# Block-doubling inversion in the delta-rule `invert`: update only the half of the columns that each level changes, with both products in one PSUM tile

A Trainium2 kernel in Tile, reviewed for correctness before it was run.

## The reference

~~~python
import math
import jax, jax.numpy as jnp
from jax import lax
import numpy as np
D_MODEL = 1024
BATCH = 1
SEQ = 1024
DEPTH = 1
D_MIX = D_MODEL
CONV_WIDTH = D_MIX // 2
CONV_GROUPS = 8
CONV_K = 3
DN_WIDTH = D_MIX - CONV_WIDTH
DN_HEADS = 4
DN_HEAD_DIM = DN_WIDTH // DN_HEADS
DN_CONV_K = 4
DN_CHUNK = 64
IN_COLS = 3 * CONV_WIDTH + 4 * DN_WIDTH + 2 * DN_HEADS
MEM_LEN = 256
X_HEADS = 4
X_HEAD_DIM = D_MODEL // X_HEADS
PEER_HEADS = 8
PEER_KEYS = 128
PEER_EXPERTS = PEER_KEYS * PEER_KEYS
PEER_TOPK = 16
PEER_QDIM = 128
PEER_HALF = PEER_QDIM // 2
PEER_BLOCK = 128
EPS = 1e-6
kernel_name = "hybrid_conv_deltanet_peer_layer"
def rms_norm(x, gain, eps=EPS):
    xf = x.astype(jnp.float32)
    y = xf * lax.rsqrt(jnp.mean(xf * xf, axis=-1, keepdims=True) + eps)
    return (y * gain.astype(jnp.float32)).astype(x.dtype)
def l2_normalize(t, eps=EPS):
    tf = t.astype(jnp.float32)
    return tf * lax.rsqrt(jnp.sum(tf * tf, axis=-1, keepdims=True) + eps)
def causal_depthwise_conv(x, w):
    k = w.shape[0]
    return lax.conv_general_dilated(
        x, w[:, None, :].astype(x.dtype), window_strides=(1,), padding=[(k - 1, 0)],
        dimension_numbers=("NWC", "WIO", "NWC"), feature_group_count=x.shape[-1])
def chunk_gated_delta_rule(q, k, v, g, beta):
    f32 = jnp.float32
    bsz, seq, nh, dk = q.shape
    dv = v.shape[-1]
    nc = seq // DN_CHUNK
    def to_chunks(t):
        t = t.astype(f32).reshape(bsz, nc, DN_CHUNK, nh, *t.shape[3:])
        return jnp.moveaxis(t, 3, 1)
    q = to_chunks(q) * (dk ** -0.5)
    k = to_chunks(k)
    v = to_chunks(v)
    beta = to_chunks(beta)
    g = jnp.cumsum(to_chunks(g), axis=-1)
    causal = jnp.tril(jnp.ones((DN_CHUNK, DN_CHUNK), dtype=bool))
    strict = jnp.tril(jnp.ones((DN_CHUNK, DN_CHUNK), dtype=bool), -1)
    diff = g[..., :, None] - g[..., None, :]
    decay = jnp.where(causal, jnp.exp(jnp.where(causal, diff, 0.0)), 0.0)
    k_beta = k * beta[..., None]
    v_beta = v * beta[..., None]
    a = jnp.where(strict, jnp.einsum("bhnid,bhnjd->bhnij", k_beta, k) * decay, 0.0)
    eye = jnp.eye(DN_CHUNK, dtype=f32)
    t_mat = lax.linalg.triangular_solve(a + eye, jnp.broadcast_to(eye, a.shape),
                                        left_side=True, lower=True, unit_diagonal=True)
    u = jnp.einsum("bhnij,bhnjd->bhnid", t_mat, v_beta)
    w = jnp.einsum("bhnij,bhnjd->bhnid", t_mat, k_beta * jnp.exp(g)[..., None])
    intra = jnp.einsum("bhnid,bhnjd->bhnij", q, k) * decay
    q_dec = q * jnp.exp(g)[..., None]
    k_dec = k * jnp.exp(g[..., -1:] - g)[..., None]
    g_last = jnp.exp(g[..., -1])
    xs = tuple(jnp.moveaxis(t, 2, 0) for t in (q_dec, k_dec, u, w, intra, g_last))
    def step(state, inp):
        q_c, k_c, u_c, w_c, a_c, gl = inp
        v_new = u_c - jnp.einsum("bhcd,bhde->bhce", w_c, state)
        o = jnp.einsum("bhcd,bhde->bhce", q_c, state) + jnp.einsum("bhij,bhje->bhie", a_c, v_new)
        state = state * gl[..., None, None] + jnp.einsum("bhcd,bhce->bhde", k_c, v_new)
        return state, o
    s0 = jnp.zeros((bsz, nh, dk, dv), f32)
    _, o = lax.scan(step, s0, xs)
    return o.transpose(1, 0, 3, 2, 4).reshape(bsz, seq, nh, dv)
def hybrid_mixer(xn, w_in, conv_w, dn_conv_w, dn_a_log, dn_dt_bias, dn_norm, w_out):
    bsz, seq, _ = xn.shape
    proj = xn @ w_in
    o1 = CONV_WIDTH
    o2 = 2 * CONV_WIDTH
    o3 = 3 * CONV_WIDTH
    o4 = o3 + 3 * DN_WIDTH
    o5 = o4 + DN_WIDTH
    o6 = o5 + DN_HEADS
    b_gate, c_gate, h_conv, qkv, z, beta_logit, a_logit = jnp.split(
        proj, [o1, o2, o3, o4, o5, o6], axis=-1)
    y_conv = b_gate * causal_depthwise_conv(c_gate * h_conv, conv_w)
    qkv = jax.nn.silu(causal_depthwise_conv(qkv, dn_conv_w))
    q, k, v = jnp.split(qkv, 3, axis=-1)
    hs = (bsz, seq, DN_HEADS, DN_HEAD_DIM)
    q = l2_normalize(q.reshape(hs))
    k = l2_normalize(k.reshape(hs))
    v = v.reshape(hs)
    beta = jax.nn.sigmoid(beta_logit.astype(jnp.float32))
    g = -jnp.exp(dn_a_log.astype(jnp.float32)) * jax.nn.softplus(
        a_logit.astype(jnp.float32) + dn_dt_bias.astype(jnp.float32))
    o = chunk_gated_delta_rule(q, k, v, g, beta)
    o = rms_norm(o, dn_norm) * jax.nn.silu(z.reshape(hs).astype(jnp.float32))
    y_dn = o.reshape(bsz, seq, DN_WIDTH).astype(xn.dtype)
    return jnp.concatenate([y_conv, y_dn], axis=-1) @ w_out
def memory_cross_attention(xn, mem_n, w_q, w_kv, w_o):
    bsz, seq, _ = xn.shape
    q = (xn @ w_q).reshape(bsz, seq, X_HEADS, X_HEAD_DIM)
    kv = (mem_n @ w_kv).reshape(bsz, mem_n.shape[1], 2, X_HEADS, X_HEAD_DIM)
    k, v = kv[:, :, 0], kv[:, :, 1]
    s = jnp.einsum("bshd,bmhd->bhsm", q, k).astype(jnp.float32) * (X_HEAD_DIM ** -0.5)
    p = jax.nn.softmax(s, axis=-1).astype(xn.dtype)
    o = jnp.einsum("bhsm,bmhd->bshd", p, v).reshape(bsz, seq, D_MODEL)
    return o @ w_o
def peer_ffn(xn, w_query, sub_keys, expert_u, expert_v):
    bsz, seq, d = xn.shape
    q = (xn @ w_query).reshape(bsz, seq, PEER_HEADS, 2, PEER_HALF)
    scores = jnp.einsum("bshpd,hpnd->bshpn", q, sub_keys).astype(jnp.float32)
    s_top, i_top = lax.top_k(scores, PEER_TOPK)
    cand = (s_top[..., 0, :, None] + s_top[..., 1, None, :]).reshape(
        bsz, seq, PEER_HEADS, PEER_TOPK * PEER_TOPK)
    cand_idx = (i_top[..., 0, :, None] * PEER_KEYS + i_top[..., 1, None, :]).reshape(
        bsz, seq, PEER_HEADS, PEER_TOPK * PEER_TOPK)
    best, pos = lax.top_k(cand, PEER_TOPK)
    idx = jnp.take_along_axis(cand_idx, pos, axis=-1)
    gates = jax.nn.softmax(best, axis=-1).astype(xn.dtype)
    n_blk = (bsz * seq) // PEER_BLOCK
    sel = PEER_HEADS * PEER_TOPK
    xb = xn.reshape(n_blk, PEER_BLOCK, d)
    ib = idx.reshape(n_blk, PEER_BLOCK, sel)
    gb = gates.reshape(n_blk, PEER_BLOCK, sel)
    def block(args):
        xt, it, gt = args
        u = expert_u[it]
        v = expert_v[it]
        act = jax.nn.gelu(jnp.einsum("td,ted->te", xt, u), approximate=False)
        return jnp.einsum("te,ted->td", gt * act, v)
    y = lax.map(block, (xb, ib, gb))
    return y.reshape(bsz, seq, d)
def setup_inputs(seed: int = 0) -> dict:
    key = jax.random.key(seed)
    ks = iter(jax.random.split(key, 32))
    f32 = jnp.float32
    L = DEPTH
    def nrm(shape, scale):
        return jax.random.normal(next(ks), shape, f32) * scale
    def gain(shape):
        return 1.0 + 0.02 * jax.random.normal(next(ks), shape, f32)
    x = nrm((BATCH, SEQ, D_MODEL), 1.0)
    mem = nrm((BATCH, MEM_LEN, D_MODEL), 1.0)
    norm_mix = gain((L, D_MODEL))
    w_in = nrm((L, D_MODEL, IN_COLS), D_MODEL ** -0.5)
    conv_w = nrm((L, CONV_K, CONV_WIDTH), CONV_K ** -0.5)
    dn_conv_w = nrm((L, DN_CONV_K, 3 * DN_WIDTH), DN_CONV_K ** -0.5)
    dn_a_log = jnp.log(jax.random.uniform(next(ks), (L, DN_HEADS), f32, 1.0, 16.0))
    dt = jnp.exp(jax.random.uniform(next(ks), (L, DN_HEADS), f32,
                                    math.log(1e-3), math.log(1e-1)))
    dn_dt_bias = dt + jnp.log(-jnp.expm1(-dt))
    dn_norm = gain((L, DN_HEAD_DIM))
    w_out = nrm((L, D_MIX, D_MODEL), D_MIX ** -0.5)
    norm_x = gain((L, D_MODEL))
    norm_mem = gain((L, D_MODEL))
    w_xq = nrm((L, D_MODEL, D_MODEL), D_MODEL ** -0.5)
    w_xkv = nrm((L, D_MODEL, 2 * D_MODEL), D_MODEL ** -0.5)
    w_xo = nrm((L, D_MODEL, D_MODEL), D_MODEL ** -0.5)
    norm_ffn = gain((L, D_MODEL))
    w_pq = nrm((L, D_MODEL, PEER_HEADS * PEER_QDIM), D_MODEL ** -0.5)
    peer_keys = nrm((L, PEER_HEADS, 2, PEER_KEYS, PEER_HALF), PEER_HALF ** -0.5)
    expert_u = nrm((L, PEER_EXPERTS, D_MODEL), D_MODEL ** -0.5)
    expert_v = nrm((L, PEER_EXPERTS, D_MODEL), PEER_TOPK ** -0.5)
    norm_final = gain((D_MODEL,))
    return {"x": x, "mem": mem, "norm_mix": norm_mix, "w_in": w_in, "conv_w": conv_w,
            "dn_conv_w": dn_conv_w, "dn_a_log": dn_a_log, "dn_dt_bias": dn_dt_bias,
            "dn_norm": dn_norm, "w_out": w_out, "norm_x": norm_x, "norm_mem": norm_mem,
            "w_xq": w_xq, "w_xkv": w_xkv, "w_xo": w_xo, "norm_ffn": norm_ffn,
            "w_pq": w_pq, "peer_keys": peer_keys, "expert_u": expert_u,
            "expert_v": expert_v, "norm_final": norm_final}
def reference(x, mem, norm_mix, w_in, conv_w, dn_conv_w, dn_a_log, dn_dt_bias, dn_norm,
              w_out, norm_x, norm_mem, w_xq, w_xkv, w_xo, norm_ffn, w_pq, peer_keys,
              expert_u, expert_v, norm_final):
    h = x
    for layer in range(DEPTH):
        h = h + hybrid_mixer(rms_norm(h, norm_mix[layer]), w_in[layer], conv_w[layer],
                             dn_conv_w[layer], dn_a_log[layer], dn_dt_bias[layer],
                             dn_norm[layer], w_out[layer])
        h = h + memory_cross_attention(rms_norm(h, norm_x[layer]),
                                       rms_norm(mem, norm_mem[layer]),
                                       w_xq[layer], w_xkv[layer], w_xo[layer])
        h = h + peer_ffn(rms_norm(h, norm_ffn[layer]), w_pq[layer], peer_keys[layer],
                         expert_u[layer], expert_v[layer])
    return rms_norm(h, norm_final)
_drawn_inputs = setup_inputs
def setup_inputs(seed=0):
    import zlib
    import numpy as np
    out = dict(_drawn_inputs(seed))
    spreads = {}
    factors = {'dn_norm': 5.282, 'norm_x': 8.0, 'norm_mem': 8.0, 'norm_ffn': 30.584, 'norm_final': 8.725}
    for name, (base, spread) in spreads.items():
        noise = np.random.default_rng([zlib.crc32(name.encode()), seed]).standard_normal(out[name].shape)
        drawn = base * np.exp(spread * noise) if base else spread * noise
        out[name] = __import__('jax').numpy.asarray(drawn.astype(out[name].dtype))
    for name, factor in factors.items():
        out[name] = (out[name] * factor).astype(out[name].dtype)
    return out
~~~

## The kernel before

This version passed the check below.

Parts that the change does not touch are left out, as marked.

~~~python
from contextlib import ExitStack
import numpy as np
import concourse.bass as bass
import concourse.bacc as bacc
import concourse.tile as tile
from concourse import mybir
from concourse.bass_utils import run_bass_kernel_spmd
F32 = mybir.dt.float32
F32R = mybir.dt.float32r
BF16 = mybir.dt.bfloat16
F16 = mybir.dt.float16
I32 = mybir.dt.int32
U16 = mybir.dt.uint16
AF = mybir.ActivationFunctionType
OP = mybir.AluOpType
AX = mybir.AxisListType
PSUM = bass.MemoryType.PSUM
P = 128
SEQ = 1024
D = 1024
KD = D // P
T = 512
NB = T // P
NCHUNK = SEQ // T
NH = 4
MEM = 256
PH = 8
TOPK = 16
NSLOT = PH * TOPK
NEXP = 16384
EPS = 1e-6
GSCALE = 16384.0
NEG = -1.0e30
LOWEST = -3.0e38
CAND = [16, 8, 5, 4, 3, 2, 2, 2] + [1] * 8
CSTART = [sum(CAND[:r]) for r in range(16)]
NCAND = sum(CAND)
NSLIP, CLOSE, PACE = 4, 3, 517
# ... lines 39 to 41 left out
NSHORT, NRAW, NHI, NLO, NG, LU, LV, VD = 6, 3, 2, 2, 6, 1, 1, 194
# ... lines 43 to 64 left out
CONST_ORDER = ["ident", "triu"]
MASK_ORDER = ["cneg", "lv", "steps", "slide", "iota"]
def merge(*gens):
    done = [0] * len(gens)
    live = [True] * len(gens)
    while any(live):
        j = min((i for i in range(len(gens)) if live[i]), key=lambda i: done[i] / gens[i][1])
# ... lines 72 to 91 left out
def _body(ctx, tc, I, out, dbg, front_only):
# ... lines 93 to 97 left out
    cp = ctx.enter_context(tc.tile_pool(name="cp", bufs=1))
    wp = ctx.enter_context(tc.tile_pool(name="wp", bufs=2))
    qp = ctx.enter_context(tc.tile_pool(name="qp", bufs=12))
    dp = ctx.enter_context(tc.tile_pool(name="dp", bufs=NSHORT))
    sp = ctx.enter_context(tc.tile_pool(name="sp", bufs=2))
    gp = ctx.enter_context(tc.tile_pool(name="gp", bufs=NG))
    pp = ctx.enter_context(tc.tile_pool(name="pp", bufs=4, space=PSUM))
    dr = ctx.enter_context(tc.tile_pool(name="dr", bufs=1, space=bass.MemoryType.DRAM))
# ... lines 106 to 108 left out
    def unit():
        return qp.tile([P, 4, T], F32, name="unit")
    def short():
        return dp.tile([P, T + 4], F32, name="d_s")
    def slip():
        return dp.tile([P, T], F32, name="t_s", bufs=NSLIP)
    banks = {"n": 0, "both": True}
    def psum():
        banks["n"] += 1
        return pp.tile([P, T], F32, name="ps" if banks["n"] % 2 or not banks["both"] else "po")
    def sums():
        return pp.tile([P, T], F32, name="po")
# ... lines 121 to 128 left out
    call = cp.tile([P, ncol], F32, name="call")
# ... lines 130 to 138 left out
    masks = cp.tile([P, nm], BF16, name="masks")
# ... lines 140 to 144 left out
    iota2 = cp.tile([P, P, 2], F16, name="iota2")
    nc.vector.tensor_copy(iota2, masks[:, 8 * P + 288:][:, :, None].to_broadcast([P, P, 2]))
    identb = cp.tile([P, P], BF16, name="identb")
    nc.vector.tensor_copy(identb, ident)
    ones1 = cp.tile([P, 1], F32, name="ones1")
    nc.vector.memset(ones1, 1.0)
    cols = cp.tile([P, 33], F32, name="cols")
    nc.sync.dma_start(cols, I["gcols"])
    g_mix, g_x, g_mem, g_ffn = (cols[:, 8 * i:8 * i + 8] for i in range(4))
    dnh = cp.tile([P, 1], F32, name="dnh")
    tsc(dnh, cols[:, 32:33], 0.5, None, op0=OP.mult)
    cw = cp.tile([P, 4, 3], F32, name="cw")
    nc.sync.dma_start(cw, I["conv_w"])
    dw = cp.tile([P, 12, 4], F32, name="dw")
    nc.sync.dma_start(dw, I["dn_conv_w"])
    hd = cp.tile([P, 2, NH], F32, name="hd")
    nc.sync.dma_start(hd, I["heads"].partition_broadcast(P))
    nea = cp.tile([P, NH], F32, name="nea")
    act(nea, hd[:, 0], AF.Exp)
    tsc(nea, nea, -1.0, None, op0=OP.mult)
    state = [cp.tile([P, NH, P], F32, name=f"state{i}") for i in range(2)]
    nc.vector.memset(state[0], 0.0)
    halo_c = cp.tile([P, 4, 2], F32, name="halo_c")
    nc.vector.memset(halo_c, 0.0)
    halo_q = cp.tile([P, 12, 3], F32, name="halo_q")
    nc.vector.memset(halo_q, 0.0)
    wba = cp.tile([P, KD, 8], F32, name="wba")
    nc.sync.dma_start(wba, I["w_ba"])
    wba_hi = cp.tile([P, KD, 8], F32R, name="wba_hi")
    act(wba_hi, wba, AF.Copy)
    wba_lo = cp.tile([P, KD, 8], F32R, name="wba_lo")
    tt(wba_lo, wba, wba_hi.bitcast(F32), op=OP.subtract)
    kmd = dr.tile([4, P, 2, MEM], F32, name="kmd")
    vmd = dr.tile([4, P, 2, 256], F32, name="vmd")
    hd2 = dr.tile([SEQ, D], F32, name="hd2")
    xnd = dr.tile([SEQ, D], F32, name="xnd")
    yd = dr.tile([SEQ, D], F32, name="yd")
    gd = dr.tile([T // 32, P, P, 32], F32, name="gd")
    def rsqrt(dst, ss, scale, eps, tag=""):
        n = list(dst.shape)
        x = sp.tile(n, F32, name="rs_x", tag=f"rs_x{n[1:]}{tag}")
        y = sp.tile(n, F32, name="rs_y", tag=f"rs_y{n[1:]}{tag}")
        t = sp.tile(n, F32, name="rs_t", tag=f"rs_t{n[1:]}{tag}", bufs=1)
# ... lines 188 to 194 left out
    def load_w(src):
        raw = wp.tile([P, D], F32, name="wraw", bufs=NRAW)
        nc.sync.dma_start(raw if len(src.shape) == 2 else raw.rearrange("p (a c) -> p a c", a=2), src)
        hi = wp.tile([P, D], F32R, name="whi", bufs=NHI)
        act(hi, raw, AF.Copy)
        lo = wp.tile([P, D], F32R, name="wlo", bufs=NLO)
        tt(lo, raw, hi.bitcast(F32), op=OP.subtract)
        return hi, lo
    def mm3(ps, lh, ll, rh, rl, first, last, open_=False):
# ... lines 204 to 210 left out
    def normalise(blocks):
        ss = sp.tile([P, NB], F32, name="ssn")
        rstd = sp.tile([P, NB], F32, name="rstdn")
# ... lines 214 to 231 left out
    def to_channels(xhi, xlo, blocks, gain):
        nt = len(blocks) * P
        for k in range(KD):
            ps = psum()
            for b, x in enumerate(blocks):
                nc.tensor.transpose(ps[:, b * P:(b + 1) * P], x[:, k * P:(k + 1) * P], ident)
            if gain is None:
                act(xhi[:, k, :nt], ps[:, :nt], AF.Copy)
                tt(xlo[:, k, :nt], ps[:, :nt], xhi[:, k, :nt].bitcast(F32), op=OP.subtract)
            else:
                act(xhi[:, k, :nt], ps[:, :nt], AF.Copy, scale=gain[:, k:k + 1])
                stt(xlo[:, k, :nt], ps[:, :nt], gain[:, k:k + 1], xhi[:, k, :nt].bitcast(F32),
                    op0=OP.mult, op1=OP.subtract)
    def proj_ct(src, x, nt):
        xhi, xlo = x
        ps = psum()
        hi, lo = load_w(src)
        for k in range(KD):
# ... lines 250 to 254 left out
    def proj_tok(wsrc, lhs, nblk, consume):
        for half in range(2):
            pss = [psum() for b in range(nblk)]
            for k in range(KD):
                cs = slice(half * 512, (half + 1) * 512)
# ... lines 260 to 269 left out
    def split_proj(wsrc, units, hv):
        nt = len(hv) * P
        xhi, xlo = split_parts(nt)
        for k in range(KD):
            src = units[k // 4][:, k % 4]
            act(xhi[:, k], src, AF.Copy)
            tt(xlo[:, k], src, xhi[:, k].bitcast(F32), op=OP.subtract)
        yield
        def put(b, half, ps):
# ... lines 279 to 281 left out
    def memory():
        xhi, xlo = split_parts(MEM)
        mb = [gp.tile([P, D], F32, name="g") for _ in range(2)]
# ... lines 285 to 303 left out
    class Chunk:
        def __init__(self, b0, nb):
            self.b0, self.nb, self.t0, self.T = b0, nb, b0 * P, nb * P
        def half(self):
            if self.T == T:
                return unit()
            if not getattr(self, "spare", None):
                u = unit().rearrange("p a t -> p (a t)")
                self.spare = [u[:, i * 2 * T:(i + 1) * 2 * T].rearrange("p (a t) -> p a t", a=4) for i in (1, 0)]
            return self.spare.pop()
        def small(self, name, lead=1, last=NH):
            f = sp.tile([P, lead * NB * last], F32, name=name)[:, :lead * self.nb * last]
            if lead == 1:
                return f.rearrange("p (b h) -> p b h", h=last)
            return f.rearrange("p (i b h) -> p i b h", i=lead, h=last)
    dsh = [P, NH, P]
    def ps4():
        return psum().rearrange("p (h i) -> p h i", h=NH)
    def inproj(c):
        t0, NB, T = c.t0, c.nb, c.T
        hshape = [P, NB, NH]
        xb = rows(NB)
        for b in range(NB):
            nc.sync.dma_start(xb[b], I["x"][t0 + b * P:t0 + (b + 1) * P])
        rstd = normalise(xb)
        for b in range(NB):
            tsc(xb[b], xb[b], rstd[:, b:b + 1], None, op0=OP.mult)
        x = split_parts(T)
        xhi, xlo = x
        to_channels(xhi, xlo, xb, g_mix)
        yield
        psl = psum()
        for b in range(NB):
            bs = slice(b * P, (b + 1) * P)
            for k in range(KD):
                mm3(psl[:, 8 * b:8 * b + 8], xhi[:, k, bs], xlo[:, k, bs], wba_hi[:, k], wba_lo[:, k],
                    k == 0, k == KD - 1)
        lg = c.small("lg", 1, 8)
        nc.vector.tensor_copy(lg.rearrange("p b c -> p (b c)"), psl[:, :8 * NB])
        beta = c.small("beta")
        act(beta, lg[:, :, 0:4], AF.Tanh, scale=0.5)
        tsc(beta, beta, 0.5, 0.5, op0=OP.mult, op1=OP.add)
        u = c.small("sp_u")
        tt(u, lg[:, :, 4:8], hd[:, 1][:, None, :].to_broadcast(hshape), op=OP.add)
        e = c.small("sp_e")
        stt(e, u, -1.0, u, op0=OP.mult, op1=OP.max)
        act(e, e, AF.Exp, scale=-1.0)
        w1 = c.small("sp_w")
        tsc(w1, e, 1.0, None, op0=OP.add)
        rw = c.small("sp_r")
        nc.vector.reciprocal(rw, w1)
        lw = c.small("sp_l")
        act(lw, w1, AF.Ln)
        stt(w1, w1, -1.0, e, op0=OP.add, op1=OP.subtract)
        tt(w1, w1, rw, op=OP.mult)
        tt(lw, lw, w1, op=OP.subtract)
        stt(u, u, 0.0, lw, op0=OP.max, op1=OP.add)
        graw = c.small("graw")
        tt(graw, u, nea[:, None, :].to_broadcast(hshape), op=OP.mult)
        yield
        qkv = []
        for i in (1, 0, 2):
            dst_u = c.half()
            qkv.append(dst_u)
            for h in range(NH):
                j = 4 * i + h
                ps = yield from proj_ct(I["w_in"][12 + j], x, T)
                raw = short()[:, :T + 3]
                nc.vector.tensor_copy(raw[:, 0:3], halo_q[:, j])
                act(raw[:, 3:T + 3], ps, AF.Copy)
                nc.vector.tensor_copy(halo_q[:, j], raw[:, T:T + 3])
                a = dst_u[:, h]
                act(a, raw[:, 0:T], AF.Copy, scale=dw[:, j, 0:1])
                for k in range(1, 4):
                    stt(a, raw[:, k:T + k], dw[:, j, k:k + 1], a, op0=OP.mult, op1=OP.add)
                th = raw[:, 0:T]
                act(th, a, AF.Tanh, scale=0.5)
                stt(a, th, 1.0, a, op0=OP.add, op1=OP.mult)
                yield
        kT, qT, vT = qkv
        pn = psum()
        for i, src in ((0, qT), (1, kT)):
            for h in range(NH):
                sq = short()[:, :T]
                act(sq, src[:, h], AF.Square)
                for b in range(NB):
                    col = (i * NB + b) * NH + h
                    nc.tensor.matmul(pn[:, col:col + 1], sq[:, b * P:(b + 1) * P], ones1,
                                     start=True, stop=True)
        rqk = c.small("rqk", 2)
        rsqrt(rqk.rearrange("p i b h -> p (i b h)"), pn[:, :2 * NB * NH], 1.0, 4 * EPS)
        rq, rk = rqk[:, 0], rqk[:, 1]
        yield
        pg = psum()
        g2 = graw.rearrange("p b h -> p (b h)")
        nbh = NB * NH
        nc.tensor.matmul(pg[:, 0:nbh], triu, g2, start=True, stop=True)
        nc.tensor.matmul(pg[:, nbh:2 * nbh], ones1.to_broadcast([P, P]), g2, start=True, stop=True)
        gc = c.small("gc", 2)
        nc.vector.tensor_copy(gc.rearrange("p i b h -> p (i b h)"), pg[:, 0:2 * nbh])
        ngc = c.small("ngc")
        tsc(ngc, gc[:, 0], -1.0, None, op0=OP.mult)
        eg = c.small("eg", 2)
        act(eg, gc, AF.Exp)
        kdf = c.small("kdf")
        tt(kdf, gc[:, 1], gc[:, 0], op=OP.subtract)
        act(kdf, kdf, AF.Exp)
        tt(kdf, kdf, rk, op=OP.mult)
        cb = c.small("cb")
        tt(cb, rk, beta, op=OP.mult)
        ff = c.small("ff")
        stt(ff, cb, -1.0, eg[:, 0], op0=OP.mult, op1=OP.mult)
        hb = c.small("hb")
        tsc(hb, beta, 0.5, None, op0=OP.mult)
        fq = c.small("fq")
        tsc(fq, rq, P ** -0.5, None, op0=OP.mult)
        fq2 = c.small("fq2")
        tt(fq2, fq, fq, op=OP.mult)
        c.qT, c.kT, c.vT = qT, kT, vT
        c.rk, c.graw, c.ngc, c.eg, c.kdf, c.cb, c.ff, c.hb, c.fq, c.fq2 = (
            rk, graw, ngc, eg, kdf, cb, ff, hb, fq, fq2)
        yc = c.half()
        for j in range(4):
            pc = yield from proj_ct(I["w_in"][4 + j], x, T)
            csb = short()[:, :T]
            act(csb, pc, AF.Copy)
            ph = yield from proj_ct(I["w_in"][8 + j], x, T)
            ch = short()[:, :T + 2]
            nc.vector.tensor_copy(ch[:, 0:2], halo_c[:, j])
            tt(ch[:, 2:T + 2], csb, ph, op=OP.mult)
            nc.vector.tensor_copy(halo_c[:, j], ch[:, T:T + 2])
            yield
            a = yc[:, j]
            act(a, ch[:, 0:T], AF.Copy, scale=cw[:, j, 0:1])
            stt(a, ch[:, 1:T + 1], cw[:, j, 1:2], a, op0=OP.mult, op1=OP.add)
            stt(a, ch[:, 2:T + 2], cw[:, j, 2:3], a, op0=OP.mult, op1=OP.add)
            pb = yield from proj_ct(I["w_in"][j], x, T)
            tt(yc[:, j], a, pb, op=OP.mult)
            yield
        zT = c.half()
        for h in range(NH):
            ps = yield from proj_ct(I["w_in"][24 + h], x, T)
            th = short()[:, :T]
            act(th, ps, AF.Tanh, scale=0.5)
            stt(zT[:, h], th, 1.0, ps, op0=OP.add, op1=OP.mult)
            yield
        c.yc, c.zT = yc, zT
        c.yd = c.half()
        c.pre = {}
    def invert(c, blks):
        pre = {}
        for b in blks:
            pre[b] = Parts([unit().rearrange("p s (h i) -> p s h i", h=NH) for _ in range(2)], 4)
        kT, qT, vT = c.kT, c.qT, c.vT
        idb = ident[:, None, :].to_broadcast(dsh)
        KDs, VB, IT, BB, TT, XX, PM, DT = range(8)
        bsl = {b: slice(b * P, (b + 1) * P) for b in blks}
        pG = {}
        for b in blks:
            d, bs = pre[b], bsl[b]
            pk = ps4()
            for h in range(NH):
                nc.tensor.transpose(pk[:, h], kT[:, h, bs], ident)
            for h in range(NH):
                act(d[:, TT, h], pk[:, h], AF.Copy, scale=c.cb[:, b, h:h + 1])
                act(d[:, KDs, h], pk[:, h], AF.Copy, scale=c.kdf[:, b, h:h + 1])
            pG[b] = ps4()
            for h in range(NH):
                nc.tensor.matmul(pG[b][:, h], c.graw[:, b, h:h + 1].to_broadcast([P, P]), triu,
                                 start=h == 0, stop=False, skip_group_check=True)
            act(d[:, PM], pG[b], AF.Exp)
        yield
        for b in blks:
            d, bs = pre[b], bsl[b]
            pkb = ps4()
            for h in range(NH):
                nc.tensor.transpose(pkb[:, h], d[:, TT, h], ident)
            act(d[:, XX], pkb, AF.Copy)
            for h in range(NH):
                nc.tensor.matmul(pG[b][:, h], identb, cnegb, start=False, stop=h == NH - 1,
                                 skip_group_check=True)
            for h in range(NH):
                act(d[:, DT, h], pG[b][:, h], AF.Exp, bias=c.ngc[:, b, h:h + 1])
        yield
        for b in blks:
            d, bs = pre[b], bsl[b]
            pA = ps4()
            for h in range(NH):
                nc.tensor.matmul(pA[:, h], kT[:, h, bs], d[:, XX, h], start=True, stop=True)
            for h in range(NH):
                stt(d[:, BB, h], pA[:, h], c.rk[:, b, h:h + 1], d[:, DT, h], op0=OP.mult, op1=OP.mult)
        yield
        for b in blks:
            d, bs = pre[b], bsl[b]
            pI = ps4()
            for h in range(NH):
                nc.tensor.matmul(pI[:, h], kT[:, h, bs], qT[:, h, bs], start=True, stop=True)
            for h in range(NH):
                stt(d[:, IT, h], pI[:, h], c.rk[:, b, h:h + 1], d[:, DT, h], op0=OP.mult, op1=OP.mult)
            tt(qT[:, :, bs], qT[:, :, bs], d[:, PM], op=OP.mult)
        def level(d, m):
            tt(d[:, DT], d[:, BB], lv[:, m][:, None, :].to_broadcast(dsh), op=OP.mult)
        for b in blks:
            d = pre[b]
            level(d, 0)
            pT = ps4()
            for h in range(NH):
                nc.tensor.transpose(pT[:, h], d[:, DT, h], ident)
            tt(d[:, TT], idb, pT, op=OP.subtract)
            tt(d[:, XX], idb, d[:, DT], op=OP.subtract)
            level(d, 1)
        yield
        for m in range(1, 7):
            for b in blks:
                d = pre[b]
                pP = ps4()
                for h in range(NH):
                    nc.tensor.matmul(pP[:, h], d[:, DT, h], d[:, TT, h], start=True, stop=True)
                act(d[:, PM], pP, AF.Copy)
                if m < 6:
                    level(d, m + 1)
            if m == 1:
                for b in blks:
                    d, bs = pre[b], bsl[b]
                    pvt = ps4()
                    for h in range(NH):
                        nc.tensor.transpose(pvt[:, h], vT[:, h, bs], ident)
                    for h in range(NH):
                        act(d[:, VB, h], pvt[:, h], AF.Copy, scale=c.hb[:, b, h:h + 1])
            yield
            for b in blks:
                d = pre[b]
                if m < 6:
                    pT = ps4()
                    for h in range(NH):
                        nc.tensor.matmul(pT[:, h], d[:, XX, h], d[:, PM, h], start=True, stop=True)
                pX = ps4()
                for h in range(NH):
                    nc.tensor.matmul(pX[:, h], d[:, PM, h], d[:, XX, h], start=True, stop=True)
                if m < 6:
                    tt(d[:, TT], d[:, TT], pT, op=OP.subtract)
                tt(d[:, XX], d[:, XX], pX, op=OP.subtract)
            yield
        c.pre.update(pre)
    def recur(c, b):
        KDs, VB, IT, BB, TT, XX, PM, DT = range(8)
        d, bs = c.pre[b], slice(b * P, (b + 1) * P)
        n = c.b0 + b
        S, Sn = state[n % 2], state[(n + 1) % 2]
        p1 = ps4()
        for h in range(NH):
            nc.tensor.matmul(p1[:, h], c.kT[:, h, bs], S[:, h], start=True, stop=True)
        r, vn, on = d[:, TT], d[:, PM], d[:, DT]
        for h in range(NH):
            stt(r[:, h], p1[:, h], c.ff[:, b, h:h + 1], d[:, VB, h], op0=OP.mult, op1=OP.add)
        yield
        p2 = ps4()
        for h in range(NH):
            nc.tensor.matmul(p2[:, h], d[:, XX, h], r[:, h], start=True, stop=True)
        act(vn, p2, AF.Copy)
        yield
        p4 = ps4()
        for h in range(NH):
            nc.tensor.matmul(p4[:, h], d[:, KDs, h], vn[:, h], start=True, stop=True)
        for h in range(NH):
            stt(Sn[:, h], S[:, h], c.eg[:, 1, b, h:h + 1], p4[:, h], op0=OP.mult, op1=OP.add)
        p3 = ps4()
        for h in range(NH):
            nc.tensor.matmul(p3[:, h], c.qT[:, h, bs], S[:, h], start=True, stop=False)
            nc.tensor.matmul(p3[:, h], d[:, IT, h], vn[:, h], start=False, stop=True)
        yield
        so = sp.tile([P, NH], F32, name="so")
        for h in range(NH):
            act(on[:, h], p3[:, h], AF.Square, accum_out=so[:, h:h + 1])
        ro = sp.tile([P, NH], F32, name="ro")
        tt(so, so, c.fq2[:, b], op=OP.mult)
        rsqrt(ro, so, 1.0 / P, EPS)
        tt(ro, ro, c.fq[:, b], op=OP.mult)
        for h in range(NH):
            act(on[:, h], p3[:, h], AF.Copy, scale=ro[:, h:h + 1])
        yield
        po = ps4()
        for h in range(NH):
            nc.tensor.transpose(po[:, h], on[:, h], ident)
        stt(c.yd[:, :, bs], po, dnh, c.zT[:, :, bs], op0=OP.mult, op1=OP.mult)
        yield
    def outproj(c):
        t0, NB, T = c.t0, c.nb, c.T
        for b in range(4):
            dbgout("yT", c.yc[:, b], (b, slice(None), slice(t0, t0 + T)))
            dbgout("yT", c.yd[:, b], (4 + b, slice(None), slice(t0, t0 + T)))
        c.h = rows(NB)
        for b in range(NB):
            nc.sync.dma_start(c.h[b], I["x"][t0 + b * P:t0 + (b + 1) * P])
        yield from split_proj(I["w_out"], [c.yc, c.yd], c.h)
        for b in range(NB):
            dbgout("h1", c.h[b], slice(t0 + b * P, t0 + (b + 1) * P))
    def cross(c):
        NB, T = c.nb, c.T
        hv = c.h
        rstd = normalise(hv)
        xs = rows(NB)
        for b in range(NB):
            tsc(xs[b], hv[b], rstd[:, b:b + 1], None, op0=OP.mult)
        x = split_parts(T)
        to_channels(x[0], x[1], xs, g_x)
        yield
        qx, ox = [], []
        pend = []
        def query(i):
            if i % 4 == 0:
                qx.append(c.half())
            ps = yield from proj_ct(I["w_xq"][i], x, T)
            act(qx[i // 4][:, i % 4], ps, AF.Copy)
        def scores(h):
            km = short()[:, :2 * MEM].rearrange("p (s m) -> p s m", s=2)
            nc.sync.dma_start(km, kmd[h])
            pr = []
            for b in range(NB):
                bs = slice(b * P, (b + 1) * P)
                if b % 2 == 0:
                    p2 = short()[:, :2 * MEM].rearrange("p (b m) -> p b m", b=2)
                ps = psum()
                for s in range(2):
                    i = 2 * h + s
                    nc.tensor.matmul(ps[:, :MEM], qx[i // 4][:, i % 4, bs], km[:, s],
                                     start=s == 0, stop=s == 1)
                mx = sp.tile([P, 1], F32, name="a_mx", bufs=4)
                nc.vector.tensor_reduce(mx, ps[:, :MEM], axis=AX.X, op=OP.max)
                tsc(mx, mx, -1.0 / 16.0, None, op0=OP.mult)
                p = p2[:, b % 2]
                sm = sp.tile([P, 1], F32, name="a_sm", bufs=4)
                act(p, ps[:, :MEM], AF.Exp, bias=mx, scale=1.0 / 16.0, accum_out=sm)
                nc.vector.reciprocal(sm, sm)
                tsc(p, p, sm, None, op0=OP.mult)
                pr.append(p)
            return pr
        def values(h, pr):
            if h % 2 == 0:
                ox.append(c.half())
            vh = short()[:, :512].rearrange("p (m c) -> p m c", m=2)
            nc.sync.dma_start(vh, vmd[h])
            pT = []
            for s in range(2):
                ps = psum()
                for b in range(NB):
                    nc.tensor.transpose(ps[:, b * P:(b + 1) * P], pr[b][:, s * P:(s + 1) * P], ident)
                t = short()[:, :T]
                act(t, ps[:, :T], AF.Copy)
                pT.append(t)
            for s in range(2):
                i = 2 * h + s
                po = psum()[:, :T]
                for m in range(2):
                    nc.tensor.matmul(po, vh[:, m, s * P:(s + 1) * P], pT[m], start=m == 0, stop=m == 1)
                act(ox[i // 4][:, i % 4], po, AF.Copy)
        yield from query(0)
        yield from query(1)
        for h in range(4):
            pr = scores(h)
            yield
            if h < 3:
                yield from query(2 * h + 2)
                yield from query(2 * h + 3)
            values(h, pr)
            yield
        yield from split_proj(I["w_xo"], ox, hv)
        for b in range(NB):
            dbgout("h2", hv[b], slice(c.t0 + b * P, c.t0 + (b + 1) * P))
    def queries(c):
        t0, NB, T = c.t0, c.nb, c.T
        hv = c.h
        rstd = normalise(hv)
        gffn = unit().rearrange("p a t -> p (a t)")[:, :D]
        nc.sync.dma_start(gffn, I["g_ffn_row"].partition_broadcast(P))
        xs = rows(NB)
        for b in range(NB):
            tb = slice(t0 + b * P, t0 + (b + 1) * P)
            nc.sync.dma_start(hd2[tb], hv[b])
            stt(xs[b], hv[b], rstd[:, b:b + 1], gffn, op0=OP.mult, op1=OP.mult)
            nc.sync.dma_start(xnd[tb], xs[b])
            dbgout("xn", xs[b], tb)
        x = split_parts(T)
        to_channels(x[0], x[1], xs, None)
        yield
        for b in range(NB):
            routes[c.b0 + b] = Route(c.b0 + b)
        for hh in range(4):
            pair = []
            keys = sp.tile([P, 2, P], F32, name="keys")
            nc.sync.dma_start(keys, I["keysT"][:, 2 * hh:2 * hh + 2])
            for i in (2 * hh, 2 * hh + 1):
                ps = yield from proj_ct(I["w_pq"][i], x, T)
                pair.append(short()[:, :T])
                act(pair[-1], ps, AF.Copy)
                yield
            for b in range(0, NB, 2):
                yield from best_keys(c.b0 + b, hh, pair, keys, b * P)
    class Route:
        def __init__(self, tb):
            self.tb = tb
            self.top = sp.tile([P, PH, 2, TOPK], F32, name="p_top", bufs=4)
            self.topi = sp.tile([P, PH, 2, TOPK], U16, name="p_topi", bufs=4)
    routes = {}
    def top16(vals, idx, row):
        nc.vector.max(vals[:, 0:8], row)
        nc.vector.max_index(idx[:, 0:8], vals[:, 0:8], row)
        nc.vector.match_replace(row, vals[:, 0:8], row, LOWEST)
        nc.vector.max(vals[:, 8:16], row)
        nc.vector.max_index(idx[:, 8:16], vals[:, 8:16], row)
    def best_keys(tb, hh, pair, keys, t0):
        sc = []
        pss = [psum(), psum()]
        for a in range(2):
            for b in range(2):
                bs = slice(t0 + b * P, t0 + (b + 1) * P)
                o = slice((2 * a + b) * P, (2 * a + b + 1) * P)
                for s in range(2):
                    ds = slice(64 * s, 64 * s + 64)
                    nc.tensor.matmul(pss[s][:, o], pair[a][ds, bs], keys[ds, a], start=True, stop=True)
        for s in range(2):
            sc.append(slip().rearrange("p (h b n) -> p h b n", h=2, b=2))
            act(sc[s].rearrange("p h b n -> p (h b n)"), pss[s], AF.Copy)
        for b in range(2):
            r = routes[tb + b]
            for a in range(2):
                for s in range(2):
                    top16(r.top[:, 2 * hh + a, s], r.topi[:, 2 * hh + a, s], sc[s][:, a, b])
        yield
    def route_close(r):
        top, topi = r.top, r.topi
        dl = sp.tile([P, PH, 2, TOPK], BF16, name="p_dl", bufs=1)
        nc.vector.tensor_copy(dl[:, :, :, 0:1], topi[:, :, :, 0:1])
        tt(dl[:, :, :, 1:], topi[:, :, :, 1:], topi[:, :, :, :TOPK - 1], op=OP.subtract)
        cq = slip()
        ca = cq[:, :PH * NCAND].rearrange("p (h n) -> p h n", h=PH)
        for q in range(8):
            n = CAND[q]
            tt(ca[:, :, CSTART[q]:CSTART[q] + n], top[:, :, 0, q:q + 1].to_broadcast([P, PH, n]),
               top[:, :, 1, 0:n], op=OP.add)
        tt(ca[:, :, CSTART[8]:], top[:, :, 0, 8:16], top[:, :, 1, 0:1].to_broadcast([P, PH, 8]), op=OP.add)
        yield
# ... lines 746 to 751 left out
        gt = gp.tile([P, PH, TOPK], F32, name="gt", bufs=5)
        tt(gt, best, best[:, :, 0:1].to_broadcast([P, PH, TOPK]), op=OP.subtract)
        act(gt, gt, AF.Exp)
        gs = sp.tile([P, PH], F32, name="p_gs")
# ... lines 756 to 758 left out
        ki = gp.tile([P, PH, TOPK], BF16, name="ki", bufs=5)
        kj = gp.tile([P, PH, TOPK], BF16, name="kj", bufs=5)
# ... lines 761 to 766 left out
        for h2 in range(0, PH, 4):
# ... lines 768 to 775 left out
            s0 = sp.tile([P, 4, TOPK], F32, name="p_s0", bufs=1)
            nc.vector.tensor_reduce(s0, v4(tm), axis=AX.X, op=OP.add)
            tt(s0, pos[:, hs], s0, op=OP.subtract)
            act(v4(pw), s0[:, :, :, None].to_broadcast(s4), AF.Copy)
            tt(ge, pw, io16[:, None, :].to_broadcast(s3), op=OP.is_ge)
# ... lines 781 to 791 left out
    def gathered(table, ii, lead):
        q = []
        for k in range(NSLOT):
            g = gp.tile([P, D], F32, name="g")
# ... lines 796 to 801 left out
    def gather_u(r):
        tb = r.tb
        xn = gp.tile([P, D], F32, name="xn", bufs=1)
        nc.sync.dma_start(xn, xnd[tb * P:(tb + 1) * P])
        idx = r.a = gp.tile([P, NSLOT], F32, name="g_a", bufs=2)
        stt(idx, r.ki, 128.0, r.kj, op0=OP.mult, op1=OP.add)
        ii = r.ii = gp.tile([P, NSLOT], I32, name="g_ii", bufs=2)
# ... lines 809 to 812 left out
    def gather_p(r):
# ... lines 814 to 816 left out
        work = gp.tile([P, D], F32, name="g_y", bufs=1)
        wT, idx, iT = work[:, 0:P], work[:, P:2 * P], work[:, 2 * P:3 * P].bitcast(I32)
        stt(idx, r.ki, 128.0, r.kj, op0=OP.mult, op1=OP.add)
        ps = psum()
        nc.tensor.transpose(ps[:, 0:P], idx, ident)
        nc.tensor.transpose(ps[:, P:2 * P], a, ident)
        nc.vector.tensor_copy(iT, ps[:, 0:P])
        act(wT, ps[:, P:2 * P], AF.Copy)
        for s in range(2):
            acc = psum()
            w2 = wT[:, 64 * s:64 * s + 64].rearrange("p (c t) -> p c t", c=2)
            for q in range(8):
                W = work[:, 512 + 256 * (q % 2):768 + 256 * (q % 2)].rearrange("p (c u t) -> p c u t", c=2, u=4)
                tt(W, w2[:, :, 4 * q:4 * q + 4][:, :, :, None].to_broadcast([P, 2, 4, 32]),
                   slide[:, None, :, 28 - 4 * q:60 - 4 * q].to_broadcast([P, 2, 4, 32]), op=OP.mult)
                for u in range(4):
                    gs = []
                    for c in range(2):
                        t = 64 * s + 32 * c + 4 * q + u
                        g = gp.tile([P, D], F32, name="g")
# ... lines 837 to 841 left out
                    def product(c, half):
                        cc = 2 * c + half
                        return nc.tensor.matmul(acc[32 * cc:32 * cc + 32], W[:, c, u],
                                                gs[c][:, half * 512:(half + 1) * 512],
                                                start=q == 0 and u == 0, stop=q == 7 and u == 3,
                                                skip_group_check=True)
                    with tc.issue_after(product(1, 0).ins):
                        product(1, 1)
# ... lines 850 to 858 left out
        y = gp.tile([P, D], F32, name="g")
        nc.sync.dma_start(y, yd[r.tb * P:(r.tb + 1) * P])
        finish(r, y)
    def finish(r, y):
        tb = slice(r.tb * P, (r.tb + 1) * P)
        h = gp.tile([P, D], F32, name="g")
        nc.sync.dma_start(h, hd2[tb])
        gf = gp.tile([P, D], F32, name="g")
        nc.sync.dma_start(gf, I["g_final_row"].partition_broadcast(P))
        tt(y, y, h, op=OP.add)
        ss = sp.tile([P, 1], F32, name="f_ss")
        act(h, y, AF.Square, accum_out=ss)
        rs = sp.tile([P, 1], F32, name="f_r")
# ... lines 872 to 874 left out
    def gather_v(r):
# ... lines 876 to 881 left out
        y = gp.tile([P, D], F32, name="g_y", bufs=1)
# ... lines 883 to 889 left out
    def densify(r, n):
        ps = psum()
        for i, src in enumerate((r.ki, r.kj)):
            nc.tensor.matmul(ps[:, i * P:(i + 1) * P], src, identb, start=True, stop=True)
        nc.tensor.transpose(ps[:, 2 * P:3 * P], r.gt, ident)
        num = gp.tile([P, 2, P], F16, name="z_n", bufs=1)
        act(num.rearrange("p s t -> p (s t)"), ps[:, :2 * P], AF.Copy)
        gp2 = gp.tile([P, 2, P], F16, name="z_g", bufs=1)
        act(gp2[:, 0], ps[:, 2 * P:3 * P], AF.Copy, scale=GSCALE)
        stt(gp2[:, 1], ps[:, 2 * P:3 * P], GSCALE, gp2[:, 0], op0=OP.mult, op1=OP.subtract)
        s8 = [P, 4, P, 2]
        iota8 = iota2[:, None].to_broadcast(s8)
        def pairs(x):
            return x.rearrange("p (g t) -> p g t", t=2)[:, :, None, :].to_broadcast(s8)
        for q in range(4):
            st = [unit().rearrange("p a t -> p (a t)").rearrange("p (j t) -> p j t", t=32) for _ in range(2)]
            for v in range(0, 32, 8):
# ... lines 907 to 913 left out
                for w in range(0, 8, 4):
                    ps = psum()
                    for u in range(4):
                        for i in range(2):
# ... lines 918 to 926 left out
    def dense(first):
# ... lines 928 to 938 left out
        def hidden(g, j0, hh, hl, gv):
# ... lines 940 to 946 left out
            act(h4, a, AF.Copy)
            tt(l4, a, h4.bitcast(F32), op=OP.subtract)
        def output(g, half, hh, hl):
            pss = [sums() for _ in range(NB)]
# ... lines 951 to 953 left out
            for jj in range(4):
# ... lines 955 to 958 left out
                for b in range(NB):
                    bs = slice(b * P, (b + 1) * P)
                    mm3(pss[b], hh[:, jj, bs], hl[:, jj, bs], vh[:, vs], vl[:, vs], g == 0 and jj == 0, False, True)
                yield
            if not y:
# ... lines 964 to 979 left out
        for b in range(NB):
# ... lines 981 to 986 left out
            ss = sp.tile([P, 1], F32, name="f_ss")
            act(o, h, AF.Square, accum_out=ss)
            rs = sp.tile([P, 1], F32, name="f_r")
# ... lines 990 to 995 left out
    def at(name, gen):
        while True:
            off = globals()[name if isinstance(name, str) else name['now']]
            try:
# ... lines 1000 to 1054 left out
def layout(x, mem, norm_mix, w_in, conv_w, dn_conv_w, dn_a_log, dn_dt_bias, dn_norm, w_out, norm_x,
           norm_mem, w_xq, w_xkv, w_xo, norm_ffn, w_pq, peer_keys, expert_u, expert_v, norm_final):
    A = np.ascontiguousarray
# ... lines 1058 to 1088 left out
def kernel(**inputs):
    arrays = layout(**{k: np.asarray(v) for k, v in inputs.items()})
    nc = bacc.Bacc("TRN2", target_bir_lowering=False, num_devices=1)
    aps = {k: nc.dram_tensor(k, a.shape, mybir.dt.from_np(a.dtype), kind="ExternalInput").ap()
           for k, a in arrays.items()}
    out = nc.dram_tensor("out", (SEQ, D), F32, kind="ExternalOutput").ap()
    with tile.TileContext(nc, schedule_with_timeline_sim=True) as tc:
        body(tc, aps, out)
    r = run_bass_kernel_spmd(nc, [arrays], core_ids=[0])
    return np.asarray(r.results[0]["out"]).reshape(1, SEQ, D)
~~~

## The change

At level m of the triangular inversion, the correction T·A_m·T is nonzero only in the even column blocks of `TT` and in the odd column blocks of its transpose `XX`. The new helper `even` takes those half-width strided views, so each product streams 64 columns per head instead of 128, and each subtraction touches half as many elements. The two half-width products for four heads fill exactly one 512-column PSUM bank, so one tile `pr` replaces `pT` and `pX`. This should cut tensor work, vector work and PSUM use in the doubling loop without changing its result.

~~~diff
--- before.py
+++ after.py
@@ -502,8 +502,10 @@
                 stt(d[:, IT, h], pI[:, h], c.rk[:, b, h:h + 1], d[:, DT, h], op0=OP.mult, op1=OP.mult)
             tt(qT[:, :, bs], qT[:, :, bs], d[:, PM], op=OP.mult)
         def level(d, m):
             tt(d[:, DT], d[:, BB], lv[:, m][:, None, :].to_broadcast(dsh), op=OP.mult)
+        def even(x, m, e):
+            return x.rearrange("p h (g s i) -> p h g s i", s=2, i=1 << m)[:, :, :, e]
         for b in blks:
             d = pre[b]
             level(d, 0)
             pT = ps4()
@@ -532,18 +534,18 @@
                         act(d[:, VB, h], pvt[:, h], AF.Copy, scale=c.hb[:, b, h:h + 1])
             yield
             for b in blks:
                 d = pre[b]
+                t2, x2 = even(d[:, TT], m, 0), even(d[:, XX], m, 1)
+                pr = psum().rearrange("p (s h g i) -> p s h g i", s=2, h=NH, i=1 << m)
                 if m < 6:
-                    pT = ps4()
                     for h in range(NH):
-                        nc.tensor.matmul(pT[:, h], d[:, XX, h], d[:, PM, h], start=True, stop=True)
-                pX = ps4()
+                        nc.tensor.matmul(pr[:, 0, h], d[:, XX, h], even(d[:, PM], m, 0)[:, h], start=True, stop=True)
                 for h in range(NH):
-                    nc.tensor.matmul(pX[:, h], d[:, PM, h], d[:, XX, h], start=True, stop=True)
+                    nc.tensor.matmul(pr[:, 1, h], d[:, PM, h], x2[:, h], start=True, stop=True)
                 if m < 6:
-                    tt(d[:, TT], d[:, TT], pT, op=OP.subtract)
-                tt(d[:, XX], d[:, XX], pX, op=OP.subtract)
+                    tt(t2, t2, pr[:, 0], op=OP.subtract)
+                tt(x2, x2, pr[:, 1], op=OP.subtract)
             yield
         c.pre.update(pre)
     def recur(c, b):
         KDs, VB, IT, BB, TT, XX, PM, DT = range(8)
~~~

## The check

The check is the build for the chip, then a run in the instruction-level simulator with its race detector on. The run must end, and the outputs must be finite and agree with the reference within bounds. The ways it can end:

A. it passes
B. a data race: two accesses to the same memory (SBUF, PSUM or DRAM) that nothing orders, a PSUM bank conflict among them
C. a semaphore race: a wait that different increments can meet, or an increment or clear that is not ordered with a wait and can change what the wait sees
D. deadlock or hang: instructions wait on each other for ever, whether the build finds the cycle, the simulator stops, or the run times out
E. NaN or inf turns up in an output or on the way
F. wrong values: finite, but they differ from the reference by more than the check allows
G. a read of memory that was never written or still holds another tile's data, or an access out of bounds
H. the build refuses the kernel: no space, an operand or instruction that the hardware rules do not allow, or a check of the builder such as low-precision accumulation
I. the chip stops the program with an error

## The review, before the run

**Are the skipped columns really zero?** This is the main risk.
- `pA` is `kT.T @ XX`, with partition j and free index i. `BB` is therefore Aᵀ, masked to i ≥ j by `cnegb`.
- `DT = BB * lv[:, m]` has partitions in even blocks of size 2^m and free indices in odd blocks. The mask contents are in omitted lines. The initial `idb - pT` and the update T − T·A_m·T are only an inverse if the levels are ordered this way.
- `TT` is T with row on the partition and column free. Before level m it is block diagonal in blocks of 2^m.
- `PM = DT.T @ TT = A_m·T` thus has odd rows and even columns.
- `XX.T @ PM` changes only even free columns of `TT`, which matches `even(d[:, TT], m, 0)` and the moving operand `even(d[:, PM], m, 0)[:, h]`.
- `PM.T @ XX` changes only odd free columns of `XX`, which matches `x2` with e=1.
- All 128 partitions are still processed. The dropped columns only ever had zero subtracted. `recur` still reads a complete `XX`.

**Shapes.**
- For i = 2^m, g = 128/(2·2^m), which is 32, 16, 8, 4, 2, 1 for m = 1..6.
- `t2` and `x2` are [128, 4, g, i]. `pr` is 2·4·g·i = 512 columns at every m.
- `pr[:, s, h]` is 64 contiguous fp32 words, and the moving operand is [128, g, i] with the same shape.
- The vector operands have at most three free dimensions. In `t2` and `x2`, head and g merge because 128 = g·2^(m+1). `densify` already uses four-dimensional broadcasts (`s8`).
- `t2` at m = 6 is built but unused.

**PSUM.**
- One bank now holds both products. Eight matmuls use `start=True, stop=True` on disjoint columns, and no group stays open. A later start clears bits, not data, just as the four heads in one bank did before.
- At m = 6 only `pr[:, 1]` is written, and only `pr[:, 1]` is read.
- The new exposure is `tt(t2, t2, pr[:, 0])` reading a bank while the tensor engine still writes `pr[:, 1]`. The PSUM page of the Trainium skill says that such sharing of bank and quadrant raises a collision even at disjoint columns.
- All eight matmuls precede both `tt` calls in the code, and the framework orders same-bank accesses within a tile. The first `tt` therefore waits for the last matmul. This costs overlap, not correctness. Each subtraction has one PSUM input, which is allowed.

**SBUF ordering.**
- In-place `tt` uses identical input and output patterns.
- The `PM` and `XX` reads by the matmuls finish before `x2` is written, because `pr` depends on them.
- The next level's `d[:, TT, h]` read overlaps the strided write, so it waits for it. Earlier writers of the untouched columns are the same vector queue, ordered before by the in-place read-modify-write.
- `level(d, m + 1)` still writes `DT` after `pP` has consumed it, as before.

**Slots, the place that deserves the least trust.**
- `psum()` alternates `ps` and `po` by a global counter while `banks["both"]` is true, four banks each. Each block now makes one allocation fewer at each of m = 1..5.
- With two or four blocks per call, the shift in each segment between yields is 2 or 4. Parity at every yield is then unchanged and all other tiles keep their tags.
- Inside the segment, block 0's `pr` takes the tag `pT` had and block 1's takes the other. At most one is live at a time in code order, so pressure does not rise.
- A call with a single block would shift parity by an odd number and could move another generator's held banks onto a fuller tag. The drivers are omitted. Chunks have two or four blocks, and the per-block loops are written for pairs, so this looks unlikely. A uniform flip is also largely symmetric.
- The yield count is unchanged, so `merge` interleaves as before.

**Numerics.** The same fp32 products feed the same subtractions. Values are unchanged apart from removed subtractions of zero.

Chances: A 89%, B 2%, C 0.5%, D 3%, E 0.5%, F 2%, G 1%, H 2%, I 0%.

Forecast: A

## The result

The version passed the check. It also gave the right result on a Trainium2 chip.

## Which parts matter

Each of these was run through the same check:

- the change without its part at lines 536 to 545 (from `if m < 6:`) of the kernel before: passed the check

## Why

**The dropped columns carried only zeros.** This is what the result rests on most.
- `TT` starts as `idb` minus the transpose of `DT`, so it holds T with rows on partitions. `XX` starts as `idb - d[:, DT]`, so it holds the transpose.
- At level m, `pP` is `DT.T @ TT`, which is A_m·T. A_m has odd block rows and even block columns, and T is still block diagonal in blocks of 2^m. `PM` therefore lives in odd rows and even columns.
- `XX.T @ PM` is T·A_m·T, with even free columns only. `even(d[:, TT], m, 0)` takes those.
- `PM.T @ XX` is its transpose, with odd free columns only. `even(d[:, XX], m, 1)` takes those.
- The old full-width subtractions removed zero from all the remaining columns, so `recur` still reads a complete `XX`.

The mask `lv` is filled in lines left out. The passing kernel before needs this level structure for its inverse to be right, and the pass at half width agrees with it.

**The shapes line up at every level.** With `i=1 << m`, g is 32, 16, 8, 4, 2 and 1 for m from 1 to 6. Two products times four heads times 64 columns is 512, exactly one bank. The moving operand, the output `pr[:, s, h]` and the view being updated all split into (g, i) in the same order.

**One bank with two products stays sound.**
- Each of the eight matmuls has `start=True, stop=True` and its own 64 columns, so no group is open when another starts. The PSUM page of the Trainium skill says a starting matmul clears status bits, not data, so the finished columns survive.
- The vector reads come after all eight matmuls in the code. The framework orders accesses to one bank of a tile, so the first `tt` cannot overlap a write to `pr[:, 1]`.
- At m = 6 only `pr[:, 1]` is written, and `if m < 6:` guards the only read of `pr[:, 0]`.

**The in-place updates are ordered.** The matmuls read `PM`, `XX` and the even half of `PM` into `pr`, and each `tt` needs `pr`. The overwrite of `XX` therefore follows its last read at that level. The next level reads all of `d[:, TT, h]`, which overlaps the strided write and waits for it. The run with the race detector on reported nothing.

**Small slips that would break it (not run).**
- Swapping 0 and 1 in all three calls of `even` would select columns where both products are zero. T would stop growing after level 0, and finite wrong values would result.
- Using one fixed block size for all m would select the wrong columns at the other levels.
- Dropping the second `if m < 6:` would read `pr[:, 0]` at m = 6, a half that nothing has written through that tile, which is the check's case G: memory never written, or still holding another tile's data.

**What the evidence does not settle.**
- The run with lines 536 to 545 left as before leaves, in effect, the old kernel with an unused helper. Its pass says only that the helper is harmless.
- The check has bounds, so bit equality with the old kernel is not shown.
- No timing is shown.
- Each block now makes one `psum()` call fewer at m = 1 to 5, which can shift the `ps`/`po` alternation. The callers are left out. The build and run show that these calls cause no deadlock, but not that every other call pattern would be safe.

## On a chip

The version did give the right result on a Trainium2 chip, so a real overlap of tensor writes and vector reads in the shared bank (which the PSUM page of the Trainium skill calls a hardware error) did not spoil the values there. The speed of the strided views, whose runs are only two fp32 values at m = 1, is shown by neither run.

## The review in hindsight

The forecast was right. The deciding step was working out that `PM` has odd rows and even columns, so that `TT` changes only in even free columns and `XX` only in odd ones. Counting 2·4·64 = 512 columns and noting that all eight matmuls precede both `tt` calls closed the bank question.

One argument was loose: "A uniform flip is also largely symmetric." The function `sums()` always takes the tag `po`, so the two tags are not interchangeable while its tiles are live, unless `banks["both"]` is false then, which makes `psum()` take `ps` every time; the lines that would set it are left out. The review's better argument was the even number of blocks per call. It rests on drivers that are left out, and the review said so. The clean build and run show that nothing went wrong there.

## What to carry to other kernels

When a change computes only part of a product, derive which rows and columns of each operand are zero at that step, and check that every view of the narrowed columns (moving operand, output and accumulator) covers the same set in the same order. When two results move into one PSUM bank, check that no accumulation group is still open in the same quadrants of the bank when a `start=True` matmul begins another there, that a reader and the writers of that bank and quadrant are ordered against each other, and that a half which some trips skip is not read on those trips. When a pool alternates tags by a counter, a change in the number of allocations can shift later tiles too, so count them per segment.
